# A change to a kernel

A Trainium2 kernel in Tile for eight cores. Each change is traced through the code before it is run; then its result is given, and at the end why.

## The inputs

From the reference program:

~~~python
D_MODEL = 1024
BATCH = 1
SEQ = 512
DEPTH = 2
GRID_W = 64
CTX_LEN = 256
N_MIXERS = 2
N_A = (DEPTH + 1) // 2
N_B = DEPTH // 2
MLA_HEADS = 8
QK_NOPE = 128
QK_ROPE = 64
V_DIM = 128
QK_DIM = QK_NOPE + QK_ROPE
Q_LORA = 384
KV_LORA = 256
ROPE_THETA = 10000.0
Q_BLOCK = 128
GM_CHUNK = 128
GM_GROUPS = 8
GM_HALF = 2 * D_MODEL
GM_GROUP_DIM = GM_HALF // GM_GROUPS
FFN_HIDDEN = 4 * D_MODEL
N_MOD = 6
EPS = 1e-6
kernel_name = "hybrid_mla_gmlp_prefix_dit"
_drawn_inputs = setup_float32
def setup_float32(seed: int = 0) -> dict:
    key = jax.random.key(0)
    ks = jax.random.split(key, 32)
    D = D_MODEL
    def nrm(k, shape, scale):
        return jax.random.normal(k, shape, jnp.float32) * scale
    def gain(k, shape):
        return 1.0 + 0.05 * jax.random.normal(k, shape, jnp.float32)
    return {
        "x": nrm(ks[0], (BATCH, SEQ, D), 1.0),
        "c": nrm(ks[1], (BATCH, D), 1.0),
        "ctx": nrm(ks[2], (BATCH, CTX_LEN, D), 1.0),
        "c_ctx": nrm(ks[3], (D,), 1.0),
        "ada_w": nrm(ks[4], (DEPTH, D, N_MOD * D), 0.5 * D ** -0.5),
        "ada_b": nrm(ks[5], (DEPTH, N_MOD * D), 0.01),
        "norm_mix_g": gain(ks[6], (DEPTH, D)),
        "norm_ffn_g": gain(ks[7], (DEPTH, D)),
        "mla_wq_a": nrm(ks[8], (N_A, D, Q_LORA), D ** -0.5),
        "mla_q_a_norm": gain(ks[9], (N_A, Q_LORA)),
        "mla_wq_b": nrm(ks[10], (N_A, Q_LORA, MLA_HEADS * QK_DIM), Q_LORA ** -0.5),
        "mla_wkv_a": nrm(ks[11], (N_A, D, KV_LORA + QK_ROPE), D ** -0.5),
        "mla_kv_a_norm": gain(ks[12], (N_A, KV_LORA)),
        "mla_wkv_b": nrm(ks[13], (N_A, KV_LORA, MLA_HEADS * (QK_NOPE + V_DIM)), KV_LORA ** -0.5),
        "mla_q_norm": gain(ks[14], (N_A, QK_DIM)),
        "mla_k_norm": gain(ks[15], (N_A, QK_DIM)),
        "mla_wo": nrm(ks[16], (N_A, MLA_HEADS * V_DIM, D), (MLA_HEADS * V_DIM) ** -0.5),
        "gm_w_in": nrm(ks[17], (N_B, D, 2 * GM_HALF), D ** -0.5),
        "gm_ln_g": gain(ks[18], (N_B, GM_HALF)),
        "gm_ln_b": nrm(ks[19], (N_B, GM_HALF), 0.02),
        "gm_ws": nrm(ks[20], (N_B, GM_GROUPS, GM_CHUNK, GM_CHUNK), GM_CHUNK ** -0.5),
        "gm_bs": gain(ks[21], (N_B, GM_GROUPS, GM_CHUNK)),
        "gm_w_out": nrm(ks[22], (N_B, GM_HALF, D), GM_HALF ** -0.5),
        "ffn_w1": nrm(ks[23], (DEPTH, D, FFN_HIDDEN), D ** -0.5),
        "ffn_w2": nrm(ks[24], (DEPTH, FFN_HIDDEN, D), FFN_HIDDEN ** -0.5),
    }
def setup_float32(seed=0):
    import zlib
    import numpy as np
    out = dict(_drawn_inputs(seed))
    spreads = {}
    factors = {'ctx': 5.172,
     'norm_mix_g': 3.273,
     'mla_q_a_norm': 8.0,
     'mla_kv_a_norm': 8.0,
     'mla_q_norm': 8.0,
     'mla_k_norm': 8.0,
     'gm_ln_g': 5.787,
     'gm_ln_b': 25.782,
     'gm_bs': 5.685,
     'norm_ffn_g': 4.388}
    for name, (base, spread) in spreads.items():
        noise = np.random.default_rng([zlib.crc32(name.encode()), seed]).standard_normal(out[name].shape)
        drawn = base * np.exp(spread * noise) if base else spread * noise
        out[name] = __import__('jax').numpy.asarray(drawn.astype(out[name].dtype))
    for name, factor in factors.items():
        out[name] = (out[name] * factor).astype(out[name].dtype)
    return out
def setup_inputs():
    return {k: jnp.asarray(v).astype(jnp.bfloat16) for k, v in setup_float32(0).items()}
~~~

## The kernel

This version passes the check below. Parts that the changes do not touch are left out, as marked.

~~~python
from contextlib import ExitStack
import numpy as np
import concourse.bass as bass
from concourse import mybir
BF = mybir.dt.bfloat16
F16 = mybir.dt.float16
F32 = mybir.dt.float32
I32 = mybir.dt.int32
AF = mybir.ActivationFunctionType
OP = mybir.AluOpType
AX = mybir.AxisListType
EPS = 1e-6
QSC = 1.0 / 16.0
def input_shard_spec():
    a = ("core_a", "core_b", "hbm")
    return {
        "ctx": (None, a, None),
        "c": (None, a),
        "c_ctx": (a,),
        "ada_w": (None, a, None),
        "ffn_w1": (None, None, a),
        "ffn_w2": (None, a, None),
# ... lines 23 to 30 left out
def _rope_table():
    tok = np.arange(512)
    row, col = (tok // 64).astype(np.float32), (tok % 64).astype(np.float32)
    inv = (np.float32(10000.0) ** (-np.arange(0, 32, 2, dtype=np.float32) / 32)).astype(np.float32)
    ar, ac = row[:, None] * inv[None], col[:, None] * inv[None]
    ang = np.concatenate([ar, ar, ac, ac], axis=-1)
    return np.concatenate([np.cos(ang).T, np.sin(ang).T], axis=0).astype(np.float32)
def _const_table():
    import ml_dtypes
    out = np.zeros((128, 384), np.float32)
    out[:, 0:128] = np.eye(128)
    e = np.eye(64)
    out[:, 128:256] = np.block([[e, e], [e, e]])
    p = np.zeros((64, 64))
    for j in range(64):
        p[j ^ 16, j] = 1
    out[0:64, 256:384] = np.concatenate([e, p], axis=1)
    return out.astype(ml_dtypes.bfloat16)
def kernel(tc, ins, outs):
    nc = tc.nc
    V, A, G, PE, SY = nc.vector, nc.scalar, nc.gpsimd, nc.tensor, nc.sync
    rope_d = nc.inline_tensor(_rope_table(), name="rope_tab")
    const_d = nc.inline_tensor(_const_table(), name="const_tab")
    ET = mybir.EngineType
    def dep(inst, on, why):
        tc.add_manual_dep(inst.ins, on.ins.name,
                          mybir.DependencyInfo(mybir.DependencyClass.Sync, mybir.DependencyReason.DATA), reason=why)
    with tc.sbuf_pool(name="wts", bufs=1) as wp, tc.sbuf_pool(name="work", bufs=2) as wk, \
# ... lines 59 to 61 left out
        def T(shape, dt, name):
            return wp.tile(shape, dt, name=name)
        def M(shape, dt, name, bufs=1):
            return mp.tile(shape, dt, name=name, bufs=bufs)
        def W(shape, dt, name):
            return wk.tile(shape, dt, name=name)
        def bank(name="bk"):
            return ps.tile([128, 512], F32, name=name, tag="bank", bufs=4)
        def dbank(name="db"):
            return ps.tile([128, 1024], F32, name=name, tag="dbank", bufs=2)
        m1r = T([128, 8, 32], F32, "m1r")
        m2r = T([128, 8, 32], F32, "m2r")
        m3r = T([128, 8, 48], F32, "m3r")
# ... lines 75 to 78 left out
        hr = [[[T([128, 8, 32, 4], F16, f"hr{i}{s}{h}") for h in range(2)] for s in range(2)] for i in range(2)]
        pr = [[[T([128, 8, 4, 32], BF, f"pr{i}{s}{h}") for h in range(2)] for s in range(2)] for i in range(2)]
# ... lines 81 to 89 left out
        ada1 = M([128, 2048], BF, "ada1")
        ada2 = M([128, 4096], BF, "ada2")
        xs = M([96, 1024], BF, "xs")
        ccol = M([128, 2], BF, "ccol")
        rows = M([37, 128], BF, "rows")
        rows2 = M([2, 192], BF, "rows2")
        brow = M([96, 128], BF, "brow")
# ... lines 97 to 101 left out
        tabo = M([128, 96], F32, "tabo")
        def kp(ap):
            return ap.rearrange("(k p) f -> p k f", p=128)
        def col(ap):
            return ap.rearrange("(p o) -> p o", o=1)
        V.memset(pesr[:], 0.0)
        with tc.collective(replica_groups=[list(range(8))], shared_outs=[t[:] for t in shared], sems=38) as cc, \
                tc.manual_schedule(engines={ET.PE, ET.Pool, ET.DVE, ET.Activation, ET.SP}):
            sem_i = [0]
            def bcast(out, in_, repeat=None, rearrange=None):
                s = cc.sems[sem_i[0]]
                sem_i[0] += 1
                kw = dict(repeat=repeat) if repeat else dict(rearrange=rearrange)
                inc = cc.remote_dma_broadcast_einops(out, in_, remote_sem=s, **kw)
                cc.wait_inc(s, inc, acquire=[out])
            def load(out, in_, gate=None):
                i = SY.dma_start(out=out, in_=in_)
                if gate is not None:
                    dep(i, gate, "load gate")
                return i
            A.dma_start(out=ccol[:, 0:1], in_=col(ins["c"][0]))
            A.dma_start(out=ada1[:, 0:1024], in_=ins["ada_w"][0, :, 0:1024])
            A.dma_start(out=ada1[:, 1024:2048], in_=ins["ada_w"][0, :, 1024:2048])
            A.preload_act_table_set("natural_log_exp_and_others")
            A.dma_start(out=cst[:], in_=const_d[:])
            pid = SY.partition_id()
            SY.dma_start(out=xs[0:32, :], in_=ins["x"][0, bass.ds(pid * 32, 32), :])
            SY.dma_start(out=xs[32:64, :], in_=ins["x"][0, bass.ds(pid * 32 + 256, 32), :])
            SY.dma_start(out=wa[:, 0:4, 384:704], in_=kp(ins["mla_wkv_a"][0])[:, 0:4, :])
            SY.dma_start(out=wa[:, 4:8, 384:704], in_=kp(ins["mla_wkv_a"][0])[:, 4:8, :])
            SY.dma_start(out=tabo[:, 0:32], in_=rope_d[:, bass.ds(pid * 32, 32)])
            SY.dma_start(out=tabo[:, 32:64], in_=rope_d[:, bass.ds(pid * 32 + 256, 32)])
            G.dma_start(out=ccol[:, 1:2], in_=col(ins["c_ctx"][:]))
            G.dma_start(out=xs[64:96, :], in_=ins["ctx"][0])
            G.dma_start(out=brow[:], in_=ins["ada_b"][:].rearrange("l (k p) -> (l k) p", p=128))
            G.dma_start(out=rows[0:16, :], in_=ins["norm_mix_g"][:].rearrange("l (k p) -> (l k) p", p=128))
            G.dma_start(out=rows[32:35, :], in_=ins["mla_q_a_norm"][0].rearrange("(k p) -> k p", p=128))
            G.dma_start(out=rows[35:37, :], in_=ins["mla_kv_a_norm"][0].rearrange("(k p) -> k p", p=128))
            G.dma_start(out=rows2[0:1, :], in_=ins["mla_q_norm"][:])
            G.dma_start(out=rows2[1:2, :], in_=ins["mla_k_norm"][:])
            G.dma_start(out=rows[16:32, :], in_=ins["norm_ffn_g"][:].rearrange("l (k p) -> (l k) p", p=128))
            idb = cst[:, 0:128]
            dupm = cst[:, 128:256]
            perm = cst[0:64, 256:384]
# ... lines 146 to 162 left out
            V.memset(tabo[64:128, 64:96], 0.0)
            def rstd_act(out, ms, scale):
                A.activation(out, ms, AF.Ln, bias=epsc[:], scale=scale)
                A.activation(out, out, AF.Exp, scale=-0.5)
            def warm(pool, n):
                p = pool()
                for _ in range(n):
                    PE.matmul(p[:], lhsT=onb[:], rhs=one5[:], start=True, stop=True)
# ... lines 171 to 176 left out
            V.tensor_tensor(cT[:], cf[:], ccol[:], OP.mult)
            idf = T([128, 128], F16, "idf")
            V.tensor_copy(idf[:], idb)
            pm = bank()
            for j in range(16):
                PE.matmul(pm[:, 2 * j:2 * j + 2], lhsT=ada1[:, 128 * j:128 * j + 128], rhs=cT[:], start=True, stop=True)
            pv = ps.tile([128, 1024], BF, name="pv", tag="bank", bufs=4)
# ... lines 184 to 190 left out
            load(wa[:, 0:4, 0:384], kp(ins["mla_wq_a"][0])[:, 0:4, :], gate=m1w)
            load(wa[:, 4:8, 0:384], kp(ins["mla_wq_a"][0])[:, 4:8, :])
            xj = M([96, 1024], BF, "xj")
            xss = M([96, 2], F32, "xss")
            A.activation(xj[:, 0:512], xs[:, 0:512], AF.Square, accum_out=xss[:, 0:1])
            V.tensor_tensor_reduce(out=xj[:, 512:1024], in0=xs[:, 512:1024], in1=xs[:, 512:1024], scale=1.0, scalar=0.0,
                                   op0=OP.mult, op1=OP.add, accum_out=xss[:, 1:2])
            V.tensor_scalar(xss[:, 1:2], xss[:, 1:2], 1.0 / 1024, EPS, OP.mult, OP.add)
            xrs = M([96, 1], F32, "xrs")
            A.activation(xrs[:], xss[:, 0:1], AF.Ln, bias=xss[:, 1:2], scale=1.0 / 1024)
            A.activation(xrs[:], xrs[:], AF.Exp, scale=-0.5)
            px = ps.tile([128, 8, 96], BF, name="px", tag="bank", bufs=4)
            for k in range(8):
                PE.transpose(px[:, k, :], xs[:, 128 * k:128 * k + 128], idb[0:96, 0:96])
            xT = T([128, 8, 96], BF, "xT")
            V.tensor_copy(xT[:], px[:])
            xdg = M([96, 96], F16, "xdg")
            V.tensor_scalar(xdg[:], idf[0:96, 0:96], xrs[:], None, OP.mult)
            prx = bank()
            PE.matmul(prx[:, 0:96], lhsT=onh1[0:96, :], rhs=xdg[:], start=True, stop=True)
            pv = ps.tile([128, 1024], BF, name="pv", tag="bank", bufs=4)
# ... lines 212 to 216 left out
            xr = M([128, 8, 96], F16, "xr")
            V.tensor_tensor(xr[:], xT[:], prx[:, 0:96].unsqueeze(1).broadcast_to([128, 8, 96]), OP.mult)
            V.tensor_copy(cols[:, 0:37], pv[:, 0:37])
            def rot_cols(eng, t, base, lo, hi):
                src = t[:, lo:hi, base:base + 64].rearrange("p k (g h i) -> p k g h i", g=2, h=2)
                dst = t[:, lo:hi, base + 64:base + 128].rearrange("p k (g h i) -> p k g h i", g=2, h=2)
                eng.tensor_scalar(dst[:, :, :, 0, :], src[:, :, :, 1, :], -1.0, None, OP.mult)
                eng.tensor_copy(dst[:, :, :, 1, :], src[:, :, :, 0, :])
            rot_cols(G, wa, 640, 0, 4)
            rot_cols(G, wa, 640, 4, 8)
            mixg = [cols[:, 8 * l:8 * l + 8] for l in range(2)]
            ffng = [cols[:, 16 + 8 * l:24 + 8 * l] for l in range(2)]
            qan, kvan = cols[:, 32:35], cols[:, 35:37]
            warm(bank, 5)
            m1 = T([128, 16, 3], F16, "m1")
            m1f = T([128, 16, 2], F32, "m1f")
            V.tensor_reduce(out=m1f[:].rearrange("p a b -> p (a b)"), in_=m1r[:].rearrange("p r f -> p f r"),
                            axis=AX.X, op=OP.add)
            g1f = T([128, 8, 2], F32, "g1f")
            V.scalar_tensor_tensor(g1f[:], m1f[:, 8:16, :], 1.0,
                                   mixg[0].unsqueeze(2).broadcast_to([128, 8, 2]), OP.add, OP.mult)
            hT = M([128, 8, 96], F16, "hT")
            for k in range(6, 8):
                A.activation(hT[:, k, 0:64], xr[:, k, 0:64], AF.Identity, bias=m1f[:, k, 0:1], scale=g1f[:, k, 0:1])
                A.activation(hT[:, k, 64:96], xr[:, k, 64:96], AF.Identity, bias=m1f[:, k, 1:2], scale=g1f[:, k, 1:2])
            gb1 = T([128, 2, 8, 2], F16, "gb1")
            V.tensor_copy(gb1[:, 0], g1f[:])
            V.tensor_copy(gb1[:, 1], m1f[:, 0:8, :])
            for lo in (0, 3):
                for i, op in ((0, OP.mult), (1, OP.add)):
                    src = xr if i == 0 else hT
                    V.tensor_tensor(hT[:, lo:lo + 3, 0:64], src[:, lo:lo + 3, 0:64],
                                    gb1[:, i, lo:lo + 3, 0:1].broadcast_to([128, 3, 64]), op)
                    V.tensor_tensor(hT[:, lo:lo + 3, 64:96], src[:, lo:lo + 3, 64:96],
                                    gb1[:, i, lo:lo + 3, 1:2].broadcast_to([128, 3, 32]), op)
            V.tensor_copy(cols[:, 38:40], pv[:, 38:40])
            V.tensor_copy(gcol[:], pv[0:64, 40:42])
            dupf = T([128, 128], F16, "dupf")
            V.tensor_copy(dupf[:], dupm)
            pg = bank()
            PE.matmul(pg[:, 0:2], lhsT=perm, rhs=gcol[:], start=True, stop=True)
            gpe = T([128, 2], F32, "gpe")
            V.tensor_copy(gpe[:], pg[:, 0:2])
            V.tensor_scalar(tabo[:], tabo[:], gpe[:, 1:2], None, OP.mult)
# ... lines 261 to 267 left out
            load(ada2[:, 0:2048], ins["ada_w"][0, :, 2048:4096])
            load(ada2[:, 2048:4096], ins["ada_w"][0, :, 4096:6144])
            pkv = bank()
            ko = (0, 1, 2, 6, 7, 3, 4, 5)
            for k in ko:
                for t in range(3):
                    PE.matmul(pkv[:, 96 * t:96 * t + 96], lhsT=wa[:, k, 384 + 128 * t:512 + 128 * t],
                              rhs=hT[:, k, :], start=(k == 0 and t == 0), stop=(k == 5 and t == 2))
            sqkv = M([128, 192], BF, "sqkv")
            A.activation(sqkv[:], pkv[:, 0:192], AF.Square)
            sqpe = M([64, 96], BF, "sqpe")
# ... lines 279 to 282 left out
            def qproj(t):
                for k in range(8):
                    PE.matmul(pq[:, 64 * t:64 * t + 64], lhsT=wa[:, k, 128 * t:128 * t + 128],
                              rhs=hT[:, k, 0:64], start=(k == 0), stop=(k == 7))
# ... lines 287 to 306 left out
            qproj(2)
            sqq = M([128, 192], BF, "sqq")
            A.activation(sqq[:], pq[:, 0:192], AF.Square)
            pn2 = bank()
            for t in range(3):
                PE.matmul(pn2[:, 0:64], lhsT=onb[:], rhs=sqq[:, 64 * t:64 * t + 64], start=(t == 0), stop=(t == 2))
            rq = M([128, 64], F32, "rq")
# ... lines 314 to 317 left out
                                               OP.mult, OP.mult)
            bcast(qr[:].rearrange("p r a b -> p r (a b)"), qs[:].rearrange("p a b -> p (a b)"),
                  repeat="R p f -> S p R f")
            def modulation(pool, w, nb, recv, lo, name):
                p = pool()
                for j in range(nb):
                    PE.matmul(p[:, j:j + 1], lhsT=w[:, 128 * j:128 * j + 128], rhs=cT[:, 0:1], start=True, stop=True)
                sm = T([128, nb], F32, name + "s")
                V.scalar_tensor_tensor(sm[:], bcol[:, lo:lo + nb], 0.125, p[:, 0:nb], OP.mult, OP.add)
                bcast(recv[:], sm[:], repeat="R p f -> S p R f")
            def modsum(nb, recv, name):
                m = T([128, nb], F32, name)
                V.tensor_reduce(out=m[:], in_=recv[:].rearrange("p r f -> p f r"), axis=AX.X, op=OP.add)
                return m
            modulation(bank, ada2, 32, m2r, 16, "m2")
            for j in range(4):
                load(wo[:, 2 * j:2 * j + 2, :], kp(ins["mla_wo"][0])[:, 2 * j:2 * j + 2, :], gate=qlast if j == 0 else None)
            def ffn_views(t, l):
                w1, w2 = kp(ins["ffn_w1"][l]), kp(ins["ffn_w2"][l])
                tv = t[:, 0:4, :].rearrange("p a b -> p (a b)").rearrange("p (k f) -> p k f", k=8)
                return tv, t[:, 4:8, :], w1, w2
# ... lines 339 to 354 left out
            def ktok(b, g):
                return kvr[:, :, b, 32 * g:32 * g + 32]
# ... lines 357 to 375 left out
            def qmm(pp, c0):
                for s in range(2):
                    for b in range(3):
                        PE.matmul(pp[:, 256 * s:256 * s + 256], lhsT=wqb[:, b, c0:c0 + 128],
                                  rhs=qr[:, :, b, 32 * s:32 * s + 32], start=(b == 0), stop=(b == 2))
# ... lines 381 to 401 left out
            def scores(t):
                S = dbank()
                for g in range(3):
                    PE.matmul(S[:, 256 * g:256 * g + 256], lhsT=qn[:, 128 * t:128 * t + 128],
                              rhs=kn[:, 256 * g:256 * g + 256], start=True, stop=False)
                    PE.matmul(S[:, 256 * g:256 * g + 256], lhsT=qp[:, 128 * t:128 * t + 128], rhs=ktok(2, g),
                              start=False, stop=True)
                Ss[t] = S
            def top(t):
                Sp = mp.tile([128, 768], F32, name="Sp", bufs=2)
                mx = wk.tile([128, 1], F32, name="mx")
                V.tensor_tensor_reduce(out=Sp[:], in0=Ss[t][:, 0:768], in1=rk[:], scale=1.0, scalar=-3.0e38,
                                       op0=OP.mult, op1=OP.max, accum_out=mx[:])
                nmx = wk.tile([128, 1], F32, name="nmx")
                V.tensor_scalar(nmx[:], mx[:], srq[:, t:t + 1], -1.0, OP.mult, OP.mult)
                Sps[t], nms[t] = Sp, nmx
            def expo(t):
                P = mp.tile([128, 768], F16, name="P", bufs=2)
                sm = wk.tile([128, 1], F32, name="sm")
                A.activation(P[:], Sps[t][:], AF.Exp, bias=nms[t][:], scale=srq[:, t:t + 1], accum_out=sm[:])
                Ps[t] = (P, sm)
            def normp(t):
                P, sm = Ps[t]
                V.reciprocal(sm[:], sm[:])
                V.tensor_scalar(P[:], P[:], sm[:], None, OP.mult)
            def flip(t):
                s, u = divmod(t, 2)
                if u == 0:
                    PTs[s] = mp.tile([128, 6, 256], F16, name="PT", bufs=2)
                pp = ps.tile([128, 6, 128], F16, name="pp", tag="bank", bufs=4)
                for b in range(6):
                    PE.transpose(pp[:, b, :], Ps[t][0][:, 128 * b:128 * b + 128], idf[:])
                return pp
            def unflip(t, pp):
                s, u = divmod(t, 2)
                V.tensor_copy(PTs[s][:, 0:3, 128 * u:128 * u + 128], pp[:, 0:3, :])
                A.copy(PTs[s][:, 3:6, 128 * u:128 * u + 128], pp[:, 3:6, :])
            def values(s):
                po = bank()
                for b in range(6):
                    PE.matmul(po[:, 0:256], lhsT=vv[:, b, :], rhs=PTs[s][:, b, :], start=(b == 0), stop=(b == 5))
                i = A.copy(osb[:, 256 * s:256 * s + 256], po[:, 0:256])
                bcast(orr[s][:], osb[:, 256 * s:256 * s + 256].rearrange("p (r t) -> p r t", r=8),
                      rearrange="R p S f -> S p R f")
                return i
# ... lines 447 to 497 left out
            def project(s):
                pw = bank()
                for b in range(8):
                    for h in range(8):
                        PE.matmul(pw[:, 32 * b:32 * b + 32], lhsT=wo[:, h, 128 * b:128 * b + 128], rhs=orr[s][:, h, :],
                                  start=(h == 0), stop=(h == 7))
                x1t = W([128, 8, 32], F32, "x1t")
                V.tensor_tensor(x1t[:], pw[:, 0:256].rearrange("p (a b) -> p a b", a=8),
                                m2[:, 0:8].unsqueeze(2).broadcast_to([128, 8, 32]), OP.mult)
                V.tensor_tensor(x1[s][:], x1t[:], xT[:, :, 32 * s:32 * s + 32], OP.add)
            project(0)
            g1 = values(1)
            load(w20[:, 2:3, :], w2d[:, 2:3, :], gate=g1)
            bk = [bank]
            class Norm:
                def __init__(self, s, x, gain, shift, dst):
                    self.s, self.x, self.gain, self.shift, self.dst = s, x, gain, shift, dst
                    self.sq = W([128, 8, 32], BF, "sq")
                def square(self, h):
                    A.activation(self.sq[:, 4 * h:4 * h + 4, :], self.x[:, 4 * h:4 * h + 4, :], AF.Square)
                def xgain(self):
                    self.xg = W([128, 8, 32], F32, "xg")
                    G.tensor_tensor(self.xg[:], self.x[:], self.gain.unsqueeze(2).broadcast_to([128, 8, 32]), OP.mult)
                def rstd_a(self):
                    pn = bk[0]()
                    for k in range(8):
                        PE.matmul(pn[:, 0:32], lhsT=onb[:], rhs=self.sq[:, k, :], start=(k == 0), stop=(k == 7))
                    r = W([128, 32], F32, "nr")
                    rstd_act(r[:], pn[:, 0:32], 1.0 / 1024)
                    self.r = r[:]
                def rstd_p1(self):
                    self.pn = pn = bk[0]()
                    for k in range(8):
                        PE.matmul(pn[0:32, 0:1], lhsT=self.sq[:, k, :], rhs=onb[:, 0:1], start=(k == 0), stop=(k == 7))
                    ms = W([32, 1], F32, "ms")
                    V.tensor_scalar(ms[:], pn[0:32, 0:1], 1.0 / 1024, EPS, OP.mult, OP.add)
                    rt = W([32, 1], F32, "rt")
                    G.tensor_tensor(rt[:], ms[:], half[0:32, 0:1], OP.pow)
                    self.rt = rt
                def diag(self):
                    self.dg = W([32, 32], F16, "dg")
                    V.tensor_scalar(self.dg[:], idf[0:32, 0:32], self.rt[:], None, OP.mult)
                def rstd_p2(self):
                    PE.matmul(self.pn[:, 64:96], lhsT=onh, rhs=self.dg[:], start=True, stop=True)
                    self.r = self.pn[:, 64:96]
                def send(self, h):
                    o = slice(4 * h, 4 * h + 4)
                    xn = W([128, 4, 32], F32, "xn")
                    V.tensor_tensor(xn[:], self.xg[:, o, :], self.r.unsqueeze(1).broadcast_to([128, 4, 32]), OP.mult)
                    hs = W([128, 32, 4], F16, f"hs{h}")
                    i = V.tensor_tensor(hs[:].rearrange("p t k -> p k t"), xn[:],
                                        self.shift[:, o].unsqueeze(2).broadcast_to([128, 4, 32]), OP.add)
                    bcast(self.dst[h][:].rearrange("p r t k -> p r (t k)"), hs[:].rearrange("p t k -> p (t k)"),
                          repeat="R p f -> S p R f")
                    return i
            def start_norm(n):
                n.square(0)
                n.square(1)
                n.xgain()
            shf0, gff0 = m2[:, 8:16], m2[:, 24:32]
            nA = Norm(0, x1[0], gf[0][:], shf0, hr[0][0])
            start_norm(nA)
            nA.rstd_a()
            nA.send(0)
            g = nA.send(1)
            load(w20[:, 3:4, :], w2d[:, 3:4, :], gate=g)
            project(1)
            modulation(bank, ada3, 48, m3r, 48, "m3")
            nB = Norm(1, x1[1], gf[0][:], shf0, hr[0][1])
            start_norm(nB)
            nB.rstd_a()
# ... lines 569 to 573 left out
            def bank2(name="b2"):
                return pp2.tile([128, 512], F32, name=name, tag="b2", bufs=8)
            bk[0] = bank2
            lp = phase.enter_context(tc.sbuf_pool(name="late", bufs=1, reuse_waits="tile"))
            def L(shape, dt, name, bufs=1):
                return lp.tile(shape, dt, name=name, bufs=bufs)
            win = L([128, 8, 512], BF, "win")
# ... lines 581 to 583 left out
            def hview(h, k):
                return h[k // 4][:, :, :, k % 4].rearrange("p r t -> p (r t)")
            class Out:
                def __init__(self, w, src, nk, gate, dst):
                    self.w, self.src, self.nk, self.gate, self.dst = w, src, nk, gate, dst
                def half(self, h):
                    w, nk = self.w, self.nk
                    part = W([128, 8, 4, 32], BF, f"part{h}")
                    ps_ = [bank2() for _ in range(4)]
                    for k0 in range(0, nk, 2):
                        for bb in range(4):
                            b = 4 * h + bb
                            for k in range(k0, k0 + 2):
                                PE.matmul(ps_[bb][:, 0:256], lhsT=w[:, k, 128 * b:128 * b + 128],
                                          rhs=self.src[:, k, :], start=(k == 0), stop=(k == nk - 1))
                    for bb in range(4):
                        b = 4 * h + bb
                        o = part[:, :, bb, :]
                        i = ps_[bb][:, 0:256].rearrange("p (r t) -> p r t", r=8)
                        if bb % 2 == 0:
                            A.activation(o, i, AF.Copy, scale=self.gate[:, b:b + 1])
                        else:
                            last = V.tensor_scalar(o, i, self.gate[:, b:b + 1], None, OP.mult)
                    bcast(self.dst[h][:].rearrange("p r a b -> p r (a b)"), part[:].rearrange("p r a b -> p r (a b)"),
                          rearrange="R p S f -> S p R f")
                    return last
            def reduce_add(dst, x, recv, h):
                p = bank2()
                for r in range(8):
                    PE.matmul(p[:, 0:128], lhsT=idb, rhs=recv[h][:, r, :, :].rearrange("p a b -> p (a b)"),
                              start=(r == 0), stop=(r == 7))
                V.tensor_tensor(dst[:, 4 * h:4 * h + 4, :].rearrange("p a b -> p (a b)"), p[:, 0:128],
                                x[:, 4 * h:4 * h + 4, :].rearrange("p a b -> p (a b)"), OP.add)
            def ffn_in(w1, h, mid=None):
                hid = W([128, 4, 256], BF, "hid")
                p = [bank2(), bank2()]
                def dst(m):
                    return p[m // 2][:, 256 * (m % 2):256 * (m % 2) + 256]
                def mms(m, kh):
                    for k in range(4 * kh, 4 * kh + 4):
                        PE.matmul(dst(m), lhsT=w1[:, k, 128 * m:128 * m + 128], rhs=hview(h, k),
                                  start=(k == 0 and m % 2 == 0), stop=(k == 7 and m % 2 == 1))
                def evac(m):
                    rl = W([128, 256], F32, "rl")
                    A.activation(rl[:], dst(m), AF.Relu)
                    V.tensor_tensor(hid[:, m, :], rl[:], rl[:], OP.mult)
                for m in range(4):
                    mms(m, 0)
                for m in range(2):
                    mms(m, 1)
                for m in range(2):
                    evac(m)
                if mid is not None:
                    mid()
                for m in range(2, 4):
                    mms(m, 1)
                for m in range(2, 4):
                    evac(m)
                return hid
            x2 = [T([128, 8, 32], F32, f"x2{s}") for s in range(2)]
            x3 = [T([128, 8, 32], F32, f"x3{s}") for s in range(2)]
            def reduce_both(dst, x, recv):
                reduce_add(dst, x, recv, 0)
                reduce_add(dst, x, recv, 1)
            gin = kp(ins["gm_w_in"][0, :, bass.ds(pid * 256, 256)])
            gin2 = kp(ins["gm_w_in"][0, :, bass.ds(pid * 256 + 2048, 256)])
            load(win[:, :, 256:512], gin2, gate=g)
            load(win[:, :, 0:256], gin)
            hidA = ffn_in(w10, hr[0][0])
            outA = Out(w20, hidA, 4, gff0, pr[0][0])
            outA.half(0)
            outA.half(1)
            m3 = modsum(48, m3r, "m3")
            gm = T([128, 8], F32, "gmg")
            V.scalar_tensor_tensor(gm[:], m3[:, 8:16], 1.0, mixg[1], OP.add, OP.mult)
# ... lines 659 to 662 left out
            pws = pp2.tile([128, 1024], BF, name="pws", tag="b2", bufs=8)
# ... lines 664 to 666 left out
            V.memset(bll[:], 0.0)
            V.tensor_copy(bll[0:2, :], lbt[:])
            V.tensor_copy(brr[0:2, :], bst[:])
            prw = bank2()
            PE.matmul(prw[0:1, 0:128], lhsT=onh1[:, 0:1], rhs=wsT[:], start=True, stop=True)
            V.tensor_copy(brr[0:1, :], prw[0:1, 0:128])
            hidB = ffn_in(w10, hr[0][1], lambda: reduce_both(x2[0], x1[0], pr[0][0]))
            nA = Norm(0, x2[0], gm[:], m3[:, 0:8], hr[1][0])
            start_norm(nA)
            nA.rstd_a()
            outB = Out(w20, hidB, 4, gff0, pr[0][1])
            nA.send(0)
            nA.send(1)
# ... lines 680 to 682 left out
            class Gmlp:
                def __init__(self, s):
                    self.s, self.h = s, hr[1][s]
                    self.pu = bank2("pu")
                    self.uu = L([128, 512], BF, "uu", 2)
                def u(self, c):
                    for k in range(8):
                        PE.matmul(self.pu[:, 256 * c:256 * c + 256], lhsT=win[:, k, 128 * c:128 * c + 128],
                                  rhs=hview(self.h, k), start=(k == 0), stop=(k == 7))
                    if c == 1:
                        A.activation(self.uu[:], self.pu[:], AF.Gelu)
                def v(self):
                    pv_ = bank2()
                    self.gv = gv = L([128, 2, 256], F16, "gv", 2)
                    st = W([128, 4], F32, "st")
                    junk = L([128, 256], F16, "junk", 2)
                    for kh in range(2):
                        for n in range(2):
                            for k in range(4 * kh, 4 * kh + 4):
                                PE.matmul(pv_[:, 256 * n:256 * n + 256], lhsT=hview(self.h, k)[:, 128 * n:128 * n + 128],
                                          rhs=win[:, k, 256:512], start=(k == 0 and n == 0), stop=(k == 7 and n == 1))
                    for n in range(2):
                        A.activation(gv[:, n, :], pv_[:, 256 * n:256 * n + 256], AF.Gelu, accum_out=st[:, n:n + 1])
                        self.last = V.tensor_tensor_reduce(out=junk[:], in0=gv[:, n, :], in1=gv[:, n, :], scale=1.0,
                                                           scalar=0.0, op0=OP.mult, op1=OP.add,
                                                           accum_out=st[:, 2 + n:3 + n])
                    bcast(lnr[self.s][:], st[:], repeat="R p f -> S p R f")
                def gain(self):
                    gv = self.gv
                    self.vg = L([128, 2, 256], F16, "vg", 2)
                    for n in range(2):
                        V.tensor_tensor(self.vg[:, n, :], gv[:, n, :], lng[:], OP.mult)
                def bias(self):
                    self.pmx = bank2()
                    for c in range(2):
                        for n in range(2):
                            PE.matmul(self.pmx[:, 256 * c + 128 * n:256 * c + 128 * n + 128],
                                      lhsT=bll[:, 128 * c:128 * c + 128], rhs=brr[:],
                                      start=(c == 0 and n == 0), stop=False)
# ... lines 722 to 740 left out
                def mix(self):
                    for c in range(2):
                        for n in range(2):
                            o = self.pmx[:, 256 * c + 128 * n:256 * c + 128 * n + 128]
                            PE.matmul(o, lhsT=self.vg[:, n, 128 * c:128 * c + 128], rhs=self.ws[:, n, :], start=False,
                                      stop=False)
                            PE.matmul(o, lhsT=self.mu[:, n, 128 * c:128 * c + 128], rhs=self.ws[:, n, :], start=False,
                                      stop=(c == 1 and n == 1))
                    self.pd = L([128, 2, 256], BF, "prod", 2)
                    for c in range(2):
                        V.tensor_tensor(self.pd[:, c, :], self.pmx[:, 256 * c:256 * c + 256],
                                        self.uu[:, 256 * c:256 * c + 256], OP.mult)
            gg = m3[:, 16:24]
            ga, gb = Gmlp(0), Gmlp(1)
            ga.v()
            load(wout[:], kp(ins["gm_w_out"][0]), gate=ga.last)
            for j in range(4):
                load(w11[:, 2 * j:2 * j + 2, :], w1e[:, 2 * j:2 * j + 2, :])
            reduce_both(x2[1], x1[1], pr[0][1])
            nB = Norm(1, x2[1], gm[:], m3[:, 0:8], hr[1][1])
            start_norm(nB)
# ... lines 762 to 767 left out
            nB.rstd_p2()
            nB.send(0)
            nB.send(1)
            warm(bank2, 4)
            ga.mix()
            outA = Out(wout, ga.pd, 2, gg, pr[1][0])
            outA.half(0)
            outA.half(1)
            gb.v()
            for j in range(4):
                load(w21[:, j:j + 1, :], w2e[:, j:j + 1, :], gate=gb.last if j == 0 else None)
            reduce_both(x3[0], x2[0], pr[1][0])
            nA = Norm(0, x3[0], gf[1][:], m3[:, 24:32], hr[0][0])
            start_norm(nA)
# ... lines 782 to 788 left out
            nA.rstd_p2()
            nA.send(0)
            nA.send(1)
            warm(bank2, 4)
            gb.mix()
            outB = Out(wout, gb.pd, 2, gg, pr[1][1])
            outB.half(0)
            outB.half(1)
            gff1 = m3[:, 40:48]
            hidA = ffn_in(w11, hr[0][0], lambda: reduce_both(x3[1], x2[1], pr[1][1]))
            nB = Norm(1, x3[1], gf[1][:], m3[:, 24:32], hr[0][1])
            start_norm(nB)
            outA = Out(w21, hidA, 4, gff1, pr[0][0])
            nB.rstd_a()
            nB.send(0)
# ... lines 804 to 806 left out
            def final(s, h):
# ... lines 808 to 810 left out
                pf = pp2.tile([32, 4, 128], BF, name="pf", tag="b2", bufs=8)
# ... lines 812 to 818 left out
                bcast(outr[s][0:32, :, 512 * h:512 * h + 512], of[:], repeat="R p f -> S p R f")
            def store(s, lo, hi, gate=None):
                i = SY.dma_start(out=outs[0][0, 256 * s:256 * s + 256, lo:hi].rearrange("(r p) f -> p r f", p=32),
                                 in_=outr[s][0:32, :, lo:hi])
                if gate is not None:
                    dep(i, gate, "store gate")
# ... lines 825 to 836 left out
~~~

## The check

Each version is built for the chip and then run in the instruction-level simulator with its race detector on. The run must end, and the outputs must be finite and agree with the reference within bounds. A version can fail by a data race, a semaphore race, a deadlock, NaN or inf, wrong values, a read of memory that it has not written, or a refusal by the build. The simulator fills memory that was never written with NaN and refuses most reads of bytes that still belong to an earlier tile. Tile gives a tile its slot at its first write; tiles of one tag take their slots in the order in which the code first writes them, while other ready work may be reordered; a deadlock over slots is found when the kernel is built.

## Change 1, to the kernel above

~~~diff
--- before.py
+++ after.py
@@ -120,25 +120,25 @@
                     dep(i, gate, "load gate")
                 return i
             A.dma_start(out=ccol[:, 0:1], in_=col(ins["c"][0]))
-            A.dma_start(out=ada1[:, 0:1024], in_=ins["ada_w"][0, :, 0:1024])
             A.dma_start(out=ada1[:, 1024:2048], in_=ins["ada_w"][0, :, 1024:2048])
             A.preload_act_table_set("natural_log_exp_and_others")
             A.dma_start(out=cst[:], in_=const_d[:])
+            A.dma_start(out=brow[:], in_=ins["ada_b"][:].rearrange("l (k p) -> (l k) p", p=128))
+            SY.dma_start(out=ada1[:, 0:1024], in_=ins["ada_w"][0, :, 0:1024])
             pid = SY.partition_id()
-            SY.dma_start(out=xs[0:32, :], in_=ins["x"][0, bass.ds(pid * 32, 32), :])
-            SY.dma_start(out=xs[32:64, :], in_=ins["x"][0, bass.ds(pid * 32 + 256, 32), :])
+            SY.dma_start(out=xs[0:64, :],
+                         in_=ins["x"][0].rearrange("(s r) d -> s r d", s=2)[:, bass.ds(pid * 32, 32), :])
             SY.dma_start(out=wa[:, 0:4, 384:704], in_=kp(ins["mla_wkv_a"][0])[:, 0:4, :])
             SY.dma_start(out=wa[:, 4:8, 384:704], in_=kp(ins["mla_wkv_a"][0])[:, 4:8, :])
             SY.dma_start(out=tabo[:, 0:32], in_=rope_d[:, bass.ds(pid * 32, 32)])
             SY.dma_start(out=tabo[:, 32:64], in_=rope_d[:, bass.ds(pid * 32 + 256, 32)])
             G.dma_start(out=ccol[:, 1:2], in_=col(ins["c_ctx"][:]))
             G.dma_start(out=xs[64:96, :], in_=ins["ctx"][0])
-            G.dma_start(out=brow[:], in_=ins["ada_b"][:].rearrange("l (k p) -> (l k) p", p=128))
             G.dma_start(out=rows[0:16, :], in_=ins["norm_mix_g"][:].rearrange("l (k p) -> (l k) p", p=128))
-            G.dma_start(out=rows[32:35, :], in_=ins["mla_q_a_norm"][0].rearrange("(k p) -> k p", p=128))
-            G.dma_start(out=rows[35:37, :], in_=ins["mla_kv_a_norm"][0].rearrange("(k p) -> k p", p=128))
             G.dma_start(out=rows2[0:1, :], in_=ins["mla_q_norm"][:])
             G.dma_start(out=rows2[1:2, :], in_=ins["mla_k_norm"][:])
+            G.dma_start(out=rows[35:37, :], in_=ins["mla_kv_a_norm"][0].rearrange("(k p) -> k p", p=128))
+            G.dma_start(out=rows[32:35, :], in_=ins["mla_q_a_norm"][0].rearrange("(k p) -> k p", p=128))
             G.dma_start(out=rows[16:32, :], in_=ins["norm_ffn_g"][:].rearrange("l (k p) -> (l k) p", p=128))
             idb = cst[:, 0:128]
             dupm = cst[:, 128:256]
@@ -177,6 +177,8 @@
             V.tensor_tensor(cT[:], cf[:], ccol[:], OP.mult)
             idf = T([128, 128], F16, "idf")
             V.tensor_copy(idf[:], idb)
+            dupf = T([128, 128], F16, "dupf")
+            V.tensor_copy(dupf[:], dupm)
             pm = bank()
             for j in range(16):
                 PE.matmul(pm[:, 2 * j:2 * j + 2], lhsT=ada1[:, 128 * j:128 * j + 128], rhs=cT[:], start=True, stop=True)
@@ -191,19 +193,16 @@
             load(wa[:, 0:4, 0:384], kp(ins["mla_wq_a"][0])[:, 0:4, :], gate=m1w)
             load(wa[:, 4:8, 0:384], kp(ins["mla_wq_a"][0])[:, 4:8, :])
             xj = M([96, 1024], BF, "xj")
-            xss = M([96, 2], F32, "xss")
-            A.activation(xj[:, 0:512], xs[:, 0:512], AF.Square, accum_out=xss[:, 0:1])
-            V.tensor_tensor_reduce(out=xj[:, 512:1024], in0=xs[:, 512:1024], in1=xs[:, 512:1024], scale=1.0, scalar=0.0,
-                                   op0=OP.mult, op1=OP.add, accum_out=xss[:, 1:2])
-            V.tensor_scalar(xss[:, 1:2], xss[:, 1:2], 1.0 / 1024, EPS, OP.mult, OP.add)
             xrs = M([96, 1], F32, "xrs")
-            A.activation(xrs[:], xss[:, 0:1], AF.Ln, bias=xss[:, 1:2], scale=1.0 / 1024)
+            A.activation(xj[:], xs[:], AF.Square, accum_out=xrs[:])
+            A.activation(xrs[:], xrs[:], AF.Ln, bias=epsc[0:96, :], scale=1.0 / 1024)
             A.activation(xrs[:], xrs[:], AF.Exp, scale=-0.5)
             px = ps.tile([128, 8, 96], BF, name="px", tag="bank", bufs=4)
             for k in range(8):
                 PE.transpose(px[:, k, :], xs[:, 128 * k:128 * k + 128], idb[0:96, 0:96])
             xT = T([128, 8, 96], BF, "xT")
             V.tensor_copy(xT[:], px[:])
+            warm(bank, 3)
             xdg = M([96, 96], F16, "xdg")
             V.tensor_scalar(xdg[:], idf[0:96, 0:96], xrs[:], None, OP.mult)
             prx = bank()
@@ -217,6 +216,11 @@
             xr = M([128, 8, 96], F16, "xr")
             V.tensor_tensor(xr[:], xT[:], prx[:, 0:96].unsqueeze(1).broadcast_to([128, 8, 96]), OP.mult)
             V.tensor_copy(cols[:, 0:37], pv[:, 0:37])
+            V.tensor_copy(cols[:, 38:40], pv[:, 38:40])
+            V.tensor_copy(gcol[:], pv[0:64, 40:42])
+            warm(bank, 2)
+            pg = bank()
+            PE.matmul(pg[:, 0:2], lhsT=perm, rhs=gcol[:], start=True, stop=True)
             def rot_cols(eng, t, base, lo, hi):
                 src = t[:, lo:hi, base:base + 64].rearrange("p k (g h i) -> p k g h i", g=2, h=2)
                 dst = t[:, lo:hi, base + 64:base + 128].rearrange("p k (g h i) -> p k g h i", g=2, h=2)
@@ -227,7 +231,7 @@
             mixg = [cols[:, 8 * l:8 * l + 8] for l in range(2)]
             ffng = [cols[:, 16 + 8 * l:24 + 8 * l] for l in range(2)]
             qan, kvan = cols[:, 32:35], cols[:, 35:37]
-            warm(bank, 5)
+            warm(bank, 1)
             m1 = T([128, 16, 3], F16, "m1")
             m1f = T([128, 16, 2], F32, "m1f")
             V.tensor_reduce(out=m1f[:].rearrange("p a b -> p (a b)"), in_=m1r[:].rearrange("p r f -> p f r"),
@@ -236,25 +240,19 @@
             V.scalar_tensor_tensor(g1f[:], m1f[:, 8:16, :], 1.0,
                                    mixg[0].unsqueeze(2).broadcast_to([128, 8, 2]), OP.add, OP.mult)
             hT = M([128, 8, 96], F16, "hT")
-            for k in range(6, 8):
+            for k in range(5, 8):
                 A.activation(hT[:, k, 0:64], xr[:, k, 0:64], AF.Identity, bias=m1f[:, k, 0:1], scale=g1f[:, k, 0:1])
                 A.activation(hT[:, k, 64:96], xr[:, k, 64:96], AF.Identity, bias=m1f[:, k, 1:2], scale=g1f[:, k, 1:2])
             gb1 = T([128, 2, 8, 2], F16, "gb1")
             V.tensor_copy(gb1[:, 0], g1f[:])
             V.tensor_copy(gb1[:, 1], m1f[:, 0:8, :])
-            for lo in (0, 3):
+            for lo, n in ((0, 3), (3, 2)):
                 for i, op in ((0, OP.mult), (1, OP.add)):
                     src = xr if i == 0 else hT
-                    V.tensor_tensor(hT[:, lo:lo + 3, 0:64], src[:, lo:lo + 3, 0:64],
-                                    gb1[:, i, lo:lo + 3, 0:1].broadcast_to([128, 3, 64]), op)
-                    V.tensor_tensor(hT[:, lo:lo + 3, 64:96], src[:, lo:lo + 3, 64:96],
-                                    gb1[:, i, lo:lo + 3, 1:2].broadcast_to([128, 3, 32]), op)
-            V.tensor_copy(cols[:, 38:40], pv[:, 38:40])
-            V.tensor_copy(gcol[:], pv[0:64, 40:42])
-            dupf = T([128, 128], F16, "dupf")
-            V.tensor_copy(dupf[:], dupm)
-            pg = bank()
-            PE.matmul(pg[:, 0:2], lhsT=perm, rhs=gcol[:], start=True, stop=True)
+                    V.tensor_tensor(hT[:, lo:lo + n, 0:64], src[:, lo:lo + n, 0:64],
+                                    gb1[:, i, lo:lo + n, 0:1].broadcast_to([128, n, 64]), op)
+                    V.tensor_tensor(hT[:, lo:lo + n, 64:96], src[:, lo:lo + n, 64:96],
+                                    gb1[:, i, lo:lo + n, 1:2].broadcast_to([128, n, 32]), op)
             gpe = T([128, 2], F32, "gpe")
             V.tensor_copy(gpe[:], pg[:, 0:2])
             V.tensor_scalar(tabo[:], tabo[:], gpe[:, 1:2], None, OP.mult)
@@ -268,11 +266,11 @@
             load(ada2[:, 0:2048], ins["ada_w"][0, :, 2048:4096])
             load(ada2[:, 2048:4096], ins["ada_w"][0, :, 4096:6144])
             pkv = bank()
-            ko = (0, 1, 2, 6, 7, 3, 4, 5)
+            ko = (0, 1, 2, 5, 6, 3, 4, 7)
             for k in ko:
                 for t in range(3):
                     PE.matmul(pkv[:, 96 * t:96 * t + 96], lhsT=wa[:, k, 384 + 128 * t:512 + 128 * t],
-                              rhs=hT[:, k, :], start=(k == 0 and t == 0), stop=(k == 5 and t == 2))
+                              rhs=hT[:, k, :], start=(k == 0 and t == 0), stop=(k == 7 and t == 2))
             sqkv = M([128, 192], BF, "sqkv")
             A.activation(sqkv[:], pkv[:, 0:192], AF.Square)
             sqpe = M([64, 96], BF, "sqpe")
@@ -307,6 +305,7 @@
             qproj(2)
             sqq = M([128, 192], BF, "sqq")
             A.activation(sqq[:], pq[:, 0:192], AF.Square)
+            warm(bank, 1)
             pn2 = bank()
             for t in range(3):
                 PE.matmul(pn2[:, 0:64], lhsT=onb[:], rhs=sqq[:, 64 * t:64 * t + 64], start=(t == 0), stop=(t == 2))
@@ -318,18 +317,27 @@
                                                OP.mult, OP.mult)
             bcast(qr[:].rearrange("p r a b -> p r (a b)"), qs[:].rearrange("p a b -> p (a b)"),
                   repeat="R p f -> S p R f")
-            def modulation(pool, w, nb, recv, lo, name):
-                p = pool()
-                for j in range(nb):
-                    PE.matmul(p[:, j:j + 1], lhsT=w[:, 128 * j:128 * j + 128], rhs=cT[:, 0:1], start=True, stop=True)
-                sm = T([128, nb], F32, name + "s")
-                V.scalar_tensor_tensor(sm[:], bcol[:, lo:lo + nb], 0.125, p[:, 0:nb], OP.mult, OP.add)
-                bcast(recv[:], sm[:], repeat="R p f -> S p R f")
+            class Modulation:
+                def __init__(self, w, nb, recv, lo, name):
+                    self.w, self.nb, self.recv, self.lo, self.name = w, nb, recv, lo, name
+                    self.p = bank()
+                def mms(self, lo, hi):
+                    for j in range(lo, hi):
+                        PE.matmul(self.p[:, j:j + 1], lhsT=self.w[:, 128 * j:128 * j + 128], rhs=cT[:, 0:1],
+                                  start=True, stop=True)
+                def send(self):
+                    nb, lo = self.nb, self.lo
+                    sm = T([128, nb], F32, self.name + "s")
+                    V.scalar_tensor_tensor(sm[:], bcol[:, lo:lo + nb], 0.125, self.p[:, 0:nb], OP.mult, OP.add)
+                    bcast(self.recv[:], sm[:], repeat="R p f -> S p R f")
             def modsum(nb, recv, name):
                 m = T([128, nb], F32, name)
                 V.tensor_reduce(out=m[:], in_=recv[:].rearrange("p r f -> p f r"), axis=AX.X, op=OP.add)
                 return m
-            modulation(bank, ada2, 32, m2r, 16, "m2")
+            mod2 = Modulation(ada2, 32, m2r, 16, "m2")
+            mod2.mms(0, 32)
+            mod2.send()
+            warm(bank, 4)
             for j in range(4):
                 load(wo[:, 2 * j:2 * j + 2, :], kp(ins["mla_wo"][0])[:, 2 * j:2 * j + 2, :], gate=qlast if j == 0 else None)
             def ffn_views(t, l):
@@ -508,6 +516,8 @@
             project(0)
             g1 = values(1)
             load(w20[:, 2:3, :], w2d[:, 2:3, :], gate=g1)
+            mod3 = Modulation(ada3, 48, m3r, 48, "m3")
+            mod3.mms(0, 32)
             bk = [bank]
             class Norm:
                 def __init__(self, s, x, gain, shift, dst):
@@ -554,6 +564,11 @@
                 n.square(0)
                 n.square(1)
                 n.xgain()
+            def mids(n, x, recv):
+                def second():
+                    reduce_add(n.x, x, recv, 1)
+                    start_norm(n)
+                return [lambda: reduce_add(n.x, x, recv, 0), second]
             shf0, gff0 = m2[:, 8:16], m2[:, 24:32]
             nA = Norm(0, x1[0], gf[0][:], shf0, hr[0][0])
             start_norm(nA)
@@ -561,8 +576,11 @@
             nA.send(0)
             g = nA.send(1)
             load(w20[:, 3:4, :], w2d[:, 3:4, :], gate=g)
+            warm(bank, 1)
             project(1)
-            modulation(bank, ada3, 48, m3r, 48, "m3")
+            mod3.mms(32, 48)
+            mod3.send()
+            warm(bank, 1)
             nB = Norm(1, x1[1], gf[0][:], shf0, hr[0][1])
             start_norm(nB)
             nB.rstd_a()
@@ -574,6 +592,8 @@
             def bank2(name="b2"):
                 return pp2.tile([128, 512], F32, name=name, tag="b2", bufs=8)
             bk[0] = bank2
+            for _ in range(4):
+                bank2()
             lp = phase.enter_context(tc.sbuf_pool(name="late", bufs=1, reuse_waits="tile"))
             def L(shape, dt, name, bufs=1):
                 return lp.tile(shape, dt, name=name, bufs=bufs)
@@ -627,14 +647,15 @@
                     rl = W([128, 256], F32, "rl")
                     A.activation(rl[:], dst(m), AF.Relu)
                     V.tensor_tensor(hid[:, m, :], rl[:], rl[:], OP.mult)
+                mids = mid or [lambda: None] * 2
                 for m in range(4):
                     mms(m, 0)
-                for m in range(2):
-                    mms(m, 1)
+                mids[0]()
+                mms(0, 1)
+                mids[1]()
+                mms(1, 1)
                 for m in range(2):
                     evac(m)
-                if mid is not None:
-                    mid()
                 for m in range(2, 4):
                     mms(m, 1)
                 for m in range(2, 4):
@@ -649,10 +670,15 @@
             gin2 = kp(ins["gm_w_in"][0, :, bass.ds(pid * 256 + 2048, 256)])
             load(win[:, :, 256:512], gin2, gate=g)
             load(win[:, :, 0:256], gin)
+            load(wout[:], kp(ins["gm_w_out"][0]))
             hidA = ffn_in(w10, hr[0][0])
             outA = Out(w20, hidA, 4, gff0, pr[0][0])
             outA.half(0)
-            outA.half(1)
+            g = outA.half(1)
+            for j in range(4):
+                load(w11[:, 2 * j:2 * j + 2, :], w1e[:, 2 * j:2 * j + 2, :], gate=g if j == 0 else None)
+            for j in range(4):
+                load(w21[:, j:j + 1, :], w2e[:, j:j + 1, :])
             m3 = modsum(48, m3r, "m3")
             gm = T([128, 8], F32, "gmg")
             V.scalar_tensor_tensor(gm[:], m3[:, 8:16], 1.0, mixg[1], OP.add, OP.mult)
@@ -667,13 +693,12 @@
             V.memset(bll[:], 0.0)
             V.tensor_copy(bll[0:2, :], lbt[:])
             V.tensor_copy(brr[0:2, :], bst[:])
+            nA = Norm(0, x2[0], gm[:], m3[:, 0:8], hr[1][0])
+            hidB = ffn_in(w10, hr[0][1], mids(nA, x1[0], pr[0][0]))
+            nA.rstd_a()
             prw = bank2()
             PE.matmul(prw[0:1, 0:128], lhsT=onh1[:, 0:1], rhs=wsT[:], start=True, stop=True)
             V.tensor_copy(brr[0:1, :], prw[0:1, 0:128])
-            hidB = ffn_in(w10, hr[0][1], lambda: reduce_both(x2[0], x1[0], pr[0][0]))
-            nA = Norm(0, x2[0], gm[:], m3[:, 0:8], hr[1][0])
-            start_norm(nA)
-            nA.rstd_a()
             outB = Out(w20, hidB, 4, gff0, pr[0][1])
             nA.send(0)
             nA.send(1)
@@ -753,9 +778,6 @@
             gg = m3[:, 16:24]
             ga, gb = Gmlp(0), Gmlp(1)
             ga.v()
-            load(wout[:], kp(ins["gm_w_out"][0]), gate=ga.last)
-            for j in range(4):
-                load(w11[:, 2 * j:2 * j + 2, :], w1e[:, 2 * j:2 * j + 2, :])
             reduce_both(x2[1], x1[1], pr[0][1])
             nB = Norm(1, x2[1], gm[:], m3[:, 0:8], hr[1][1])
             start_norm(nB)
@@ -768,14 +790,12 @@
             nB.rstd_p2()
             nB.send(0)
             nB.send(1)
-            warm(bank2, 4)
+            warm(bank2, 1)
             ga.mix()
             outA = Out(wout, ga.pd, 2, gg, pr[1][0])
             outA.half(0)
             outA.half(1)
             gb.v()
-            for j in range(4):
-                load(w21[:, j:j + 1, :], w2e[:, j:j + 1, :], gate=gb.last if j == 0 else None)
             reduce_both(x3[0], x2[0], pr[1][0])
             nA = Norm(0, x3[0], gf[1][:], m3[:, 24:32], hr[0][0])
             start_norm(nA)
@@ -789,15 +809,14 @@
             nA.rstd_p2()
             nA.send(0)
             nA.send(1)
-            warm(bank2, 4)
+            warm(bank2, 1)
             gb.mix()
             outB = Out(wout, gb.pd, 2, gg, pr[1][1])
             outB.half(0)
             outB.half(1)
             gff1 = m3[:, 40:48]
-            hidA = ffn_in(w11, hr[0][0], lambda: reduce_both(x3[1], x2[1], pr[1][1]))
             nB = Norm(1, x3[1], gf[1][:], m3[:, 24:32], hr[0][1])
-            start_norm(nB)
+            hidA = ffn_in(w11, hr[0][0], mids(nB, x2[1], pr[1][1]))
             outA = Out(w21, hidA, 4, gff1, pr[0][0])
             nB.rstd_a()
             nB.send(0)
~~~

### Trace

1. Hunks in order.
   - Startup DMAs: `ada1[:, 0:1024]` moves to SY and `brow` to the Activation queue. Two `xs` loads become one with a [2,32,1024] source. The `rows` loads are reordered.
   - `dupf` moves up; its shape is unchanged.
   - `xss` goes. One `Square` fills `xj` and accumulates into `xrs`; `Ln` takes `epsc[0:96, :]`. `warm(bank, 3)` is new.
   - The copies of `pv` columns 38:42 and the `pg` matmul move up, with `warm(bank, 2)`; the later `warm(bank, 5)` becomes 1.
   - `hT`: ACT does k=5..7, DVE does 0..2 and 3..4. `ko` and the stop condition change.
   - `warm(bank, 1)` before `pn2`.
   - `modulation` becomes a class. `mod3`'s bank is written in two parts around `nA` and `project(1)`.
   - `mids` is added, along with four unwritten `bank2()` tiles.
   - `ffn_in` runs the reductions earlier, and the second one also starts a norm.
   - Loads of `wout`, `w11` and `w21` move up; `prw` moves down; `warm(bank2, 4)` becomes 1.

2. Startup. `x[0]` is [512,1024]. With s=2, r is 256, and the slice takes rows pid*32..+31 of each half. For pid=3 that is 96..127 and 352..383, the same rows as the two old loads (96, and 96+256=352). The destination `xs[0:64, :]` walks 64 rows in the same order, s outer. Does the differing rank matter (3-D against 2-D)? Both hold 65,536 elements with 1024-element runs. The Trainium skill's DMA page describes choosing the engine count from each side's own slowest dim, here 2 and 64, so k=2: slow but legal. Whether the builder demands equal shapes is not shown by any printed line; this stays a small risk. The queue moves are plain copies, legal from SP and ACT, and their readers depend on the tiles.

3. `A.activation(xj[:], xs[:], AF.Square, accum_out=xrs[:])` sums 1024 squares per row in fp32, then `Ln(xrs/1024 + epsc)`. Before, the value was sum0/1024 + (sum1/1024 + EPS), which is the same number if `epsc` holds EPS. `rstd_act` uses `epsc` with `scale`, as the norms need. Its memset is in left-out lines; `rstd_act` is defined before this point, so the name is known, but the memset's place is not seen. `xss` has no other printed reader.

4. `dupf` copies `dupm`, a slice of `cst`, already bound and already the source of `idf`. Its reader lies in lines 287 to 306, after both the old and the new place.

5. Are `pv[:, 38:40]` and `pv[0:64, 40:42]` written before the moved copies? Everything from `xr = M(...)` to the old copies is printed and contains no write of `pv`; the writes must be in lines 212 to 216 or before, ahead of the new place as well. `pg` then reads `gcol`, written by the copy just above it.

6. Slots of tag `bank` (4) here: `px`, warm, `prx`, `pv`, warm, `pg`, warm, then `pkv`. The PE waits for `gcol` before `pg`. DVE reaches `gcol` after `xr`, which needs `prx`, earlier on the PE. `pg` is freed by the `gpe` copy, which follows the `hT` operations; those need `m1r`, `xr` and `cols`, and nothing that the PE issues after `pg`. A warm tile has no reader, so only its own matmuls hold it. At most `pv`, `pg` and one or two others overlap, so no cycle forms.

7. `hT` coverage: DVE lo=0,n=3 gives 0,1,2; lo=3,n=2 gives 3,4; ACT gives 5,6,7. All eight are written once complete, and the in-place add still follows the multiply. `ko` = (0,1,2,5,6,3,4,7) names each k once. First trip k=0,t=0 starts the bank; t=1,2 find clear bits and overwrite, as the PSUM page of the Trainium skill states. Middle trip k=6 accumulates. Last trip is k=7,t=2 and carries the stop.

8. `warm(bank, 1)` before `pn2` takes a slot that its own five or fewer matmuls release, so `pn2` cannot be starved by it.

9. `mod3.mms(0, 32)` reads `ada3` ahead of `project(1)`. Could a load of `ada3` lie between the new and the old place? All lines between are printed and load only `w20`; so the load precedes. The bank: each column is a single start/stop matmul. Later starts (j=32..47) clear bits, not data, so columns 0..31 survive until `p[:, 0:nb]` is read with nb=48. Slots from there: `mod3.p`, nA's `pn`, warm, `pw` make four. The next warm needs one back: `pn` went at `rstd_act`, and `mod3.p` is read by a DVE instruction that waits only on matmuls already issued. `send` stays where the m3 broadcast was, so the semaphore index order of `bcast` is unchanged.

10. Four bare `bank2()` calls: with slots given at first write they hold nothing. What a never-written tile does otherwise is not printed.

11. `ffn_in` for hidB: `mms(0..3, 0)`, `mids[0]`, `mms(0,1)`, `mids[1]`, `mms(1,1)`, two evacuations, `mms(2,1)`, `mms(3,1)`, the other two evacuations. `p[0]` gets its start at m=0,k=0 and its stop at m=1,k=7; `p[1]` likewise for m=2,3. `reduce_add` uses its own banks, so no start clears these bits. Live b2 tiles are two plus up to two, of eight. Is there a cycle among engines? PE waits for `pr[0][0]`, sent by `outA.half` earlier on every core. DVE adds, then ACT squares and Pool `xgain`, then ACT Relu after `mms(1,1)`. Each waits only on earlier items. `gm` and `m3` are computed before. The layer-1 call with `x3[1]` and `pr[1][1]` follows the same shape after `outB`'s halves.

12. Remote reuse: the second writes to `hr[0][0]`, `hr[0][1]` and `pr[0][0]` still follow data returned from all cores. For `pr[0][0]`, a sender needs the second `hr[0][0]` from every core, which needs that core's `x3[0]`, hence `x2[0]`, hence its read of the old `pr[0][0]`. The chain is untouched by the earlier reduction.

13. `nA.rstd_a()` before `prw`: `prw` still follows `wsT` and the `brr[0:2, :]` copy, so row 0 is overwritten last.

14. Loads. `g = outA.half(1)` is the DVE instruction of bb=3. SY waits on something already queued, so no loop. Does `w11` share bytes with `w10`, still read by hidB, or `w21` with `w20`, read by outB? `ffn_views(t, l)` takes the tile as an argument and `w1e`, `w2e` name layer 1 separately, which points to a second tile; the allocation is in left-out lines. If one tile served both, hidB would use layer-1 weights. Nothing printed shows that. `wout` and `win` are separate names; dropping `gate=ga.last` removes an ordering wait, while tile dependencies still order the load before `outA` reads it.

15. Weighing. No printed line produces a fault. The riskiest new access is the early load of `w11`/`w21` while layer-0 weights are in use, closed as far as visible by the separate tile argument of `ffn_views`. Next is the mixed-rank `xs` load, closed by equal element order. The forecast is that the version passes.

Verdict before the run: it passes the check (chance of passing: 79 in 100).

### Result

The version passed the check.

## Why change 1 passed

A near version read memory that it had not written, or went out of bounds:

~~~text
concourse.bass_interp.WorkerFailure: Worker process crashed during simulation: 1 (exit code 1), 2 (exit code 1), 3 (exit code 1), 4 (exit code 1), 5 (exit code 1), 7 (exit code 1), 8 (exit code 1)
Worker 1 raised ValueError: xs_136: access pattern [[32768, 2], [1, 32768]] at element offset 0, with 2-byte elements, spans bytes [0, 65536) of each partition, counted from the tensor's first byte there, but the tensor's bytes there are [0, 2048). On trn2 a run past the end does not wrap into the next partition: it lands on whatever is allocated after the tensor in the same one. Keep the access inside the tensor, or allocate one tensor that covers the whole range
[cut]
~~~

From that version to this one:

~~~diff
--- before.py
+++ after.py
@@ -127,5 +127,5 @@
             SY.dma_start(out=ada1[:, 0:1024], in_=ins["ada_w"][0, :, 0:1024])
             pid = SY.partition_id()
-            SY.dma_start(out=xs[0:64, :].rearrange("(s r) d -> s r d", s=2),
+            SY.dma_start(out=xs[0:64, :],
                          in_=ins["x"][0].rearrange("(s r) d -> s r d", s=2)[:, bass.ds(pid * 32, 32), :])
             SY.dma_start(out=wa[:, 0:4, 384:704], in_=kp(ins["mla_wkv_a"][0])[:, 0:4, :])
~~~

The `xs` load is where this could most easily have broken. Two DMAs became one, with the source viewed as `"(s r) d -> s r d"`, s=2. The destination stays `xs[0:64, :]`: 64 partitions, each with one run of 1,024 bf16 elements, 2,048 bytes. The source yields rows `pid * 32` to `pid * 32 + 31` of each half, s outermost, so its order matches partitions 0 to 63 and the values are those of the two old loads.

The near version differs only in `xs[0:64, :].rearrange("(s r) d -> s r d", s=2)` on the destination. Its message prints the pattern `[[32768, 2], [1, 32768]]`: dim 0 has become s, stepping 32 rows, and r and d have merged into a run of 32 × 1,024 = 32,768 elements. That run spans 65,536 bytes where the tensor has 2,048 per partition.

The deciding rule is in the message and in the Trainium skill's DMA page: partitions come from dim 0 alone, and a run past the row's end stays in the same partition. The skill page says such a DMA builds and runs on the chip and writes unrelated bytes; the simulator refused it. The regrouping is harmless on the DRAM side.

The trace in hindsight. The forecast was right. Step 2 decided the startup case: row ranges 96..127 and 352..383, and 65,536 elements, recount correctly. It closed the mixed-rank load by element order, without the rule that an SBUF side takes partitions from dim 0, which is what the near version broke. Step 15 ranked that load second. Steps 3, 4, 9, 10 and 14 lean on left-out lines or a guess: the `epsc` memset, the place of the readers of `dupf`, the `ada3` load, the bare `bank2()` tiles, and separate storage for `w11` and `w21`. The pass settles these for the simulator, and the builder's acceptance of ranks 3 and 2. Not traced: `warm(bank, 4)` after `mod2.send()`; the pass covers it.

To carry over. When DMAs into SBUF are merged, check that the regrouping is on the DRAM side and that only dim 0 of the SBUF pattern steps partitions, with each run inside the row.
